# A change to a kernel

A Trainium2 kernel in raw Bass. Each change is traced through the code before it is run; then its result is given, and at the end why.

## The inputs

From the reference program:

~~~python
D_MODEL = 1024
BATCH = 1
SEQ = 512
DEPTH = 1
GRID_W = 64
CTX_LEN = 256
MLA_HEADS = 8
QK_NOPE = 64
QK_ROPE = 32
QK_DIM = QK_NOPE + QK_ROPE
V_DIM = 64
Q_LORA = 384
KV_LORA = 256
ROPE_THETA = 10000.0
Q_BLOCK = 128
F_GROUPS = 4
F_GROUP_DIM = 128
D_F = F_GROUPS * F_GROUP_DIM
OFF_Q = 0
OFF_KV = OFF_Q + Q_LORA
OFF_KPE = OFF_KV + KV_LORA
OFF_F = OFF_KPE + QK_ROPE
OFF_GA = OFF_F + D_F
OFF_GB = OFF_GA + D_MODEL
N_IN = OFF_GB + D_MODEL
N_EXPERTS = 16
D_EXPERT = 512
CAPACITY_FACTOR = 2
EPS = 1e-6
LRU_HEADS = 16
LRU_HEAD_DIM = 64
D_LRU = LRU_HEADS * LRU_HEAD_DIM
SC_GROUPS = 8
SC_GROUP_DIM = 64
D_SC = SC_GROUPS * SC_GROUP_DIM
D_MIX = D_LRU + D_SC
D_IN = 2 * D_LRU + 3 * D_SC
LRU_CONV_WIDTH = 4
SC_CONV_WIDTH = 3
RG_C = 8.0
D_FF = 3 * D_MODEL
FFN_CONV_WIDTH = 3
_drawn_inputs = setup_inputs
def setup_inputs(seed=0):
    out = dict(first_inputs(seed))
    for name, value in second_inputs(seed + 1).items():
        if name != "x":
            out[name + "_2"] = value
    return out
def setup_inputs(seed=0):
    import zlib
    import numpy as np
    out = dict(_drawn_inputs(seed))
    spreads = {}
    factors = {'ctx': 5.746,
     'c_ctx': 4.001,
     'b_mod': 3.425,
     'norm1_g': 8.0,
     'q_a_norm_g': 8.0,
     'kv_a_norm_g': 8.0,
     'w_q_up': 3.367,
     'q_norm_g': 8.0,
     'k_norm_g': 8.0,
     'norm2_g': 7.982,
     'norm1_g_2': 3.651,
     'lru_ba_2': 64.0,
     'lru_bx_2': 64.0,
     'norm2_g_2': 22.408,
     'final_g_2': 7.484,
     'lru_conv_b_2': 8.0}
    for name, (base, spread) in spreads.items():
        noise = np.random.default_rng([zlib.crc32(name.encode()), seed]).standard_normal(out[name].shape)
        drawn = base * np.exp(spread * noise) if base else spread * noise
        out[name] = __import__('jax').numpy.asarray(drawn.astype(out[name].dtype))
    for name, factor in factors.items():
        out[name] = (out[name] * factor).astype(out[name].dtype)
    return out
~~~

## The kernel

This version passes the check below. Parts that the changes do not touch are left out, as marked.

~~~python
import concourse.bass as bass
from concourse import mybir
from contextlib import ExitStack
F32 = mybir.dt.float32
F32R = mybir.dt.float32r
I32 = mybir.dt.int32
U32 = mybir.dt.uint32
ALU = mybir.AluOpType
ACT = mybir.ActivationFunctionType
AX = mybir.AxisListType
P = 128
T = 512
TC = 256
TK = T + TC
D = 1024
KD = D // P
EPS = 1e-6
# ... lines 18 to 25 left out
TT = T // P
KT = TK // P
# ... lines 28 to 49 left out
HH = H // 2
QW = HH * QK
# ... lines 52 to 82 left out
        self.bank, self.freed, self.prev = [], [], []
# ... lines 84 to 206 left out
SUM_BANKS = (7, 6)
# ... lines 208 to 210 left out
def make_plan():
# ... lines 212 to 214 left out
    p.add("ssq_x", by=("rcol_done", 1), bank=5)
# ... lines 216 to 221 left out
    p.add("ssq_cc", by=("rcol_done", 2), bank=7)
# ... lines 223 to 231 left out
    for g in range(NF):
        p.add("f", g, by=("lo_done", SPLITS["f", g] + 1), split=blocks(s1, S1_F + g * 8 * B, 8 if g < NF - 1 else 12))
        if g == 1:
            p.add("kr", by=("kr_done", 1), bank=6)
            p.add("ssq_c", by=("rcol_done", 3), bank=7)
# ... lines 237 to 255 left out
    def four_o(j, bank=None):
# ... lines 257 to 394 left out
def build(nc, stream, cols_d, x_d, ctx_d, router_d, wab_d, rope_t_d, dftc_d, ident_d, iota_d, xt_d, out):
    with ExitStack() as ctx:
# ... lines 397 to 418 left out
        eps, csil = part(24, 1), part(32, 16)
# ... lines 420 to 422 left out
        ny, rcol, kpe_s = part(136, 10), part(146, 10), part(156, KT)
        shift_r = part(168, NE)
        r2 = part(212, 10)
        root = part(208, TT)
# ... lines 427 to 500 left out
        xg = at("xg", R + 32, [P, 2, D])
        ids = at("ids", R + 126.5 + 192 / 256, [P, PAIRS], U32)
        h2t = at("h2t", R + 56, [P, TT, D])
# ... lines 504 to 506 left out
        ye_hi = at("ye_hi", R + 72, [P, D], F32R)
        ye_lo = at("ye_lo", R + 76, [P, D], F32R)
# ... lines 509 to 549 left out
        y_out = at("y_out", R + 16, [P, TT, D])
# ... lines 551 to 556 left out
        psum = nc.alloc_psum_tensor("psum", [P, 8, T], F32)
        first_pre = psum[:, PLAN.bank[TILE["rows", 0]], :]
# ... lines 559 to 592 left out
        cols_done = sem("cols_done")
# ... lines 594 to 610 left out
        rcol_done = sem("rcol_done")
# ... lines 612 to 643 left out
        root_done = sem("root_done")
# ... lines 645 to 653 left out
        freeing = {"act": freed_act, "dve": freed_dve, "lo_done": lo_done, "resid_done": resid_done,
# ... lines 655 to 657 left out
                   "rcol_done": rcol_done, "lru_b_done": lru_b_done, "gcol_done": gcol_done}
# ... lines 659 to 661 left out
        def bank(*name):
            return psum[:, PLAN.bank[TILE[name]], :]
# ... lines 664 to 800 left out
        def _(pe):
            mm = nc.tensor.matmul
            seen = [0]
            def open_tile(*name):
# ... lines 805 to 808 left out
                return psum[:, PLAN.bank[t], :]
# ... lines 810 to 827 left out
            def done(ins):
                ins.then_inc(tile_full, 1)
# ... lines 830 to 856 left out
            def idle_products(n, bank):
                for _ in range(n):
                    mm(psum[:, bank, 0:P], ones[:], ones[:], start=True, stop=True)
            def columns(o, at, src, tiles, rows=P, start=True, stop=True):
                for t in range(tiles):
                    last = mm(o[:, at + t:at + t + 1], src[:, t * P:(t + 1) * P], one[0:rows, :],
                              start=start and t == 0, stop=stop, skip_group_check=True)
                return last
            def broadcast(o, at, tiles, rows=P):
                for t in range(tiles):
                    last = mm(o[0:rows, t * P:(t + 1) * P], rcol[:, at + t:at + t + 1].to_broadcast([P, rows]), ident[:],
# ... lines 868 to 870 left out
            def wait_rcol():
                rcols[0] += 1
                pe.wait_ge(rcol_done, rcols[0])
            def row_sums(o, src, j):
                return mm(o[32 * (j % 4):32 * (j % 4) + 32, :], ones[:, 0:32], src[:, j, :], start=j < 4, stop=j >= 4)
            def sum_columns(name, rows_name, src, tiles):
                o = open_tile(name)
                pe.wait_ge(freed_act, PLAN.freed_count(TILE[rows_name]))
                for t in range(tiles):
                    last = mm(o[:, t:t + 1], src[:, t * P:(t + 1) * P], col("sel"), start=True, stop=True)
# ... lines 881 to 961 left out
            def latent_columns(k):
                o = psum[:, PLAN.bank[TILE["ssq_c"]], :]
                if k == 0:
                    pe.wait_ge(latent_sums, 4)
                for t in range(2 * k, min(2 * k + 2, TT + KT)):
                    src, at_ = (sq_q, t) if t < TT else (sq_kv, t - TT)
                    last = mm(o[:, t:t + 1], src[:, 0, at_ * P:(at_ + 1) * P], one, start=t == 0, stop=True,
# ... lines 969 to 1080 left out
            def pv_pair(h, k):
# ... lines 1082 to 1084 left out
                for s in range(2):
                    last = mm(psum[s * VD:s * VD + VD, 6 + h % 2, :], v[:, k + s, h * VD:h * VD + VD], probs[k + s][:],
# ... lines 1087 to 1120 left out
                if h + 1 < H - 1:
                    max_row(h + 1)
                if h + 2 < H:
                    head_t(h + 2)
            prob_sums(H // 2 - 1)
            att_x = lambda k: (att_hi[:, k, :], att_lo[:, k, :])
            project_two([open_tile("attn_o", j) for j in range(4)],
                        lambda i, k: weights(SPLIT0["wo"], (i * 4 + k) * B, B), att_x, SPLITS["attn", 0], 4)
            for j in range(4, KD):
                done(project(open_tile("attn_o", j), SPLIT0["wo"], j * 4 * B, B, range(4), att_x))
            added = [0]
            def acc_columns(acc):
                added[0] += KD - 2
                pe.wait_ge(sq_added, added[0])
                columns(psum[:, 7, :], 0, acc[:], TT, stop=False)
            def last_columns(norm, buf, slots):
                pe.wait_ge(sq_done, SQ0 + (norm + 1) * KD)
                columns(psum[:, 7, :], 0, buf[:, (KD - 2) % slots, :], TT, start=False).then_inc(cols_done, 1)
            def group_squares(b):
                for i in range(4):
                    pe.wait_ge(sq_done, SQ0 + KD + 4 * b + i + 1)
                    last = mm(psum[32 * i:32 * i + 32, 6, :], ones[:, 0:32], sq_8[:, 4 * b + i, :], start=b == 0, stop=b == 1)
                last.then_inc(group_summed, 1)
            def group_columns():
                pe.wait_ge(rows_copied, 2)
                for t in range(TT):
                    last = mm(psum[:, 7, t:t + 1], sum_rows[:, t * P:(t + 1) * P], col("sel"), start=True, stop=True)
                last.then_inc(cols_done, 1)
            def rstd_rows():
                wait_rcol()
                broadcast(psum[:, 6, :], 0, TT).then_inc(bc_full, 1)
            merged_x = lambda k: (m_hi[:, k, :], m_lo[:, k, :])
            project_two((open_tile("merged", 0), open_tile("merged", 1)),
                        lambda i, k: weights(SPLIT0["w_out"], (i * 8 + k) * B, B), merged_x, SPLITS["m", 0])
            lgr = open_tile("lg_rows")
            pe.wait_ge(router_g_done, 1)
            def logit_rows(b):
                pe.wait_ge(resid_done, KD + 4 * b + 4)
                for i in range(4):
                    last = mm(lgr[32 * i:32 * i + 32, :], router_g[:, 4 * b + i, :], x1[:, 4 * b + i, :],
                              start=b == 0, stop=b == 1)
                return last
            def x_tok(t, half):
                o = open_tile("x_tok", t, half)
                for k in range(4):
                    last = nc.tensor.transpose(o[:, k * P:(k + 1) * P], x1[:, half * 4 + k, t * P:(t + 1) * P], ident[:])
                done(last)
            for j in range(2, KD):
                done(project(open_tile("merged", j), SPLIT0["w_out"], j * 8 * B, B, ks, merged_x))
                if j == 5:
# ... lines 1171 to 1179 stand in the diff
                last = mm(o[:, t * NE:(t + 1) * NE], lg_sb[:, t * P:(t + 1) * P], col("sel", 0, NE), start=True, stop=True)
            done(last)
            for t, half in X_TOK[2:4]:
                x_tok(t, half)
            o = open_tile("aff_t")
            pe.wait_ge(aff_done, 1)
            for t in range(TT):
                last = nc.tensor.transpose(o[0:NE, t * P:(t + 1) * P], aff[:, t, :], ident[:])
            done(last)
            for t, half in X_TOK[4:]:
                x_tok(t, half)
            o = open_tile("work_t")
            idle_products(38, 6)
            pe.wait_ge(work_done, 1)
            for t in range(TT):
                last = nc.tensor.transpose(o[:, t * NE:(t + 1) * NE], work[:, t * P:(t + 1) * P], ident[0:NE, 0:NE])
            done(last)
            pe.wait_ge(freed_act, PLAN.freed_count(TILE["x_tok", TT - 1, 1]))
            idle_products(1, 0)
            o = open_tile("ranks")
            pe.wait_ge(tri_done, 1)
            pe.wait_ge(freed_dve, PLAN.freed_count(TILE["work_t"]))
            mm(o[:, 0:TT * NE], tri[:], chosen_t[:].rearrange("p t e -> p (t e)"), start=True, stop=False)
            for t in range(1, TT):
                last = mm(o[:, t * NE:TT * NE].rearrange("p (t e) -> p t e", e=NE), ones_r[:],
                          chosen_t[:, t - 1:t, :].to_broadcast([P, TT - t, NE]), start=False, stop=t == TT - 1)
            done(last)
            def token_ids(i):
                o = open_tile("ids", i)
                n = 2 if i < OWN_GATES else 6
                if n == 6:
                    pe.wait_ge(affs_done, 1)
                for t in range(TT):
                    pe.wait_ge(picks_done, TT * i + t + 1)
                    last = mm(o[:, 0:n], pick_tok[:, i % 4, t, :], tok_affs[:, t, i, 0:n], start=t == 0, stop=t == TT - 1)
                done(last)
            def dispatch(i, u):
                o = open_tile("xe", i, u)
                pe.wait_ge(gathered[i % 2], 16 * (i // 2 + 1))
                for k in range(4):
                    last = nc.tensor.transpose(o[:, k * P:(k + 1) * P], xg[:, i % 2, (4 * u + k) * P:(4 * u + k + 1) * P],
                                               ident[:])
                done(last)
            def gate_values(i):
                o = open_tile("gates", i)
                pe.wait_ge(affs_done, 1)
                for t in range(TT):
                    last = mm(o[:, 0:4], pick_tok[:, i % 4, t, :], tok_affs[:, t, i, 2:6], start=t == 0, stop=t == TT - 1)
                done(last)
            def onehot(i):
# ... lines 1230 to 1375 left out
            def quarter(q, behind=lambda t: None, last_half=None):
# ... lines 1377 to 1385 left out
                project_two((psum[:, 0, :], psum[:, 1, :]), lambda i, k: ww((i * KD + k) * B), bx, SPLITS["g2", 0])
                behind(1)
                for t in range(2, FFN_TILES):
                    if t == 2 * FQ:
                        bank_free(q, t)
                        bank_free(q, t + 1)
                        for k in range(FQ):
                            pe.wait_ge(lo_done, q * FQ + SPLITS["ff", 0, k] + 1)
                            for i in range(2):
                                last = mm3(psum[:, (t + i) % 5, :], ww((2 * FQ * KD + i * FQ + k) * B),
# ... lines 1396 to 1401 left out
                    if t == FFN_TILES - 1 and last_half is not None:
                        for s in range(2):
                            if s == 0:
                                bank_free(q, t)
                            for k in range(FQ):
                                tok = slice(s * FH, s * FH + FH)
                                last = mm3(psum[:, LAST_BANKS[s], 0:FH], ww((2 * FQ * KD + (KD - 1) * FQ + k) * B),
# ... lines 1409 to 1414 left out
                    o = psum[:, t % 5, :]
# ... lines 1416 to 1434 left out
            def token_tile(n):
                t, half = Y_TILES[n]
                o = psum[:, Y_BANKS[n], :]
# ... lines 1438 to 1453 left out
            def half_columns(s):
                tok = slice(s * FH, s * FH + FH)
                o = psum[:, SUM_BANKS[s], :]
                columns(o, 0, sq_acc3[:, tok], 2, stop=False)
                pe.wait_ge(sq_done, SQ0 + 4 * KD + s)
                columns(o, 0, sq_last[:, (KD - 2) % 4, tok], 2, start=False).then_inc(cols_done, 1)
# ... lines 1460 to 1475 left out
        def _(act):
# ... lines 1477 to 1493 left out
            def hi(dst, src, **kw):
                A(dst, src, ACT.Identity if "bias" in kw else ACT.Copy, **kw).then_inc(hi_done, 1)
            pres = [0]
            def hi_of_pre(dst, src, **kw):
                pres[0] += 1
                act.wait_ge(pre_done, pres[0])
                hi(dst, src, **kw)
# ... lines 1501 to 1512 left out
            def h_hi_part(j):
                hi_of_pre(h_hi[:, j, :], first_pre if j == 0 else pre[:, j % 2, :], bias=mod[:, j, 0:1])
# ... lines 1515 to 1535 left out
            for j in range(KD):
                hi_of_pre(hc_hi[:, j, :], pre[:, j % 2, 0:TC], bias=mod[:, j, 1:2])
# ... lines 1538 to 1540 left out
            def square(dst, src):
                A(dst, src, ACT.Square).then_inc(sq_done, 1)
            for j in range(QL):
                o = take("cq", j)
                square(sq_q[:, j, :], o)
                hi(cq_hi[:, j, :], o, scale=col("q_a_norm_g", j))
            for j in range(KL):
# ... lines 1548 to 1551 left out
                hi(ckv_hi[:, j, 0:T], o, scale=col("kv_a_norm_g", j))
# ... lines 1553 to 1555 left out
            for j in range(KL):
                hi(ckv_hi[:, j, T:TK], o[:, j * TC:(j + 1) * TC], scale=col("kv_a_norm_g", j))
# ... lines 1558 to 1594 left out
            for t in range(KT):
                A(v[:, t, :], take("v", t), ACT.Copy, scale=rcol[:, TT + t:TT + t + 1]).then_inc(freed_act, 1)
            def gain(name):
                return cols[0:QK, COLS[name]:COLS[name] + 1]
            def head_hi(h, part):
                if part == 0:
                    hi(q_hi[h % 2][0:QK, :], take("qT", h)[0:QK, :], scale=gain("q_gain"))
                elif part == 1:
                    hi(k_hi[h % 2][0:QK, 0:T], take("kT", h, 0)[0:QK, :], scale=gain("k_gain"))
                else:
                    hi(k_hi[h % 2][0:QK, T:TK], take("kT", h, 1)[0:QK, 0:TC], scale=gain("k_gain"))
            def max_row(h):
                A(q_hi[h % 2][QK:QK + 1, :], take("mx_row", h)[0:1, :], ACT.Copy, scale=-1.0).then_inc(freed_act, 1)
            def output(h):
                act.wait_ge(o_full, h + 1)
                r0 = (h % 2) * VD
                A(att[r0:r0 + VD, h // 2, :], psum[VD - r0:2 * VD - r0, 6 + h % 2, :], ACT.Copy).then_inc(o_raw, 1)
# ... lines 1612 to 1621 left out
            nc.scalar.preload_act_table(ACT.Exp)
            max_row(0)
            for h in range(H):
                if h + 1 < H:
                    head_hi(h + 1, 0)
                    head_hi(h + 1, 1)
                if h == 0:
                    head_hi(1, 2)
                for k in range(KT):
                    o = take("sT", h, k)
                    if h >= 1:
                        act.wait_ge(psum_done, (KT - 1) * (h - 1) + max(k, 1))
                    A(probs[k][:], o, ACT.Exp, scale=QK ** -0.5).then_inc(freed_act, 1)
                    if k == 0 and 1 <= h < H - 1:
                        head_hi(h + 1, 2)
                    if k == 1 and h >= 1:
                        output(h - 1)
                    if k == 2 and h >= 2 and h % 2 == 0:
                        output_sums(h // 2 - 1)
                    if h == H - 1 and k >= 3:
                        act.wait_ge(att_done, k - 2)
                        hi(att_hi[:, k - 3, :], att[:, k - 3, :])
                if h + 1 < H:
                    max_row(h + 1)
            output(H - 1)
            output_sums(H // 2 - 1)
            act.wait_ge(att_done, 4)
            act.dma_start(x1[:], x_d).then_inc(x_again, 16)
            hi(att_hi[:, 3, :], att[:, 3, :])
            for j in range(KD):
                split_weights(TILE["attn_o", j])
                if j >= 1:
                    hi_of_pre(m_hi[:, j - 1, :], m_tmp[:, (j - 1) % 2, :])
            hi_of_pre(m_hi[:, KD - 1, :], m_tmp[:, (KD - 1) % 2, :])
            added = [0]
            def residual_squares(names, buf, base, slots=2, part=None, acc=None):
                for j in range(KD):
                    if names is not None:
                        split_weights(TILE[names + (j,)])
                    act.wait_ge(resid_done, base + j + 1)
                    if part is not None:
                        hi(b_hi[:, j, :], x1[:, j, :], scale=col(part, j))
                    if acc is None:
                        dst = buf[:, j, :]
                    elif j == 0:
                        dst = acc[:]
                    else:
                        if j > slots:
                            act.wait_ge(sq_added, added[0] + j - slots)
                        dst = buf[:, (j - 1) % slots, :]
                    A(dst, x1[:, j, :], ACT.Square).then_inc(sq_done, 1)
                if acc is not None:
# ... lines 1674 to 1681 stand in the diff
            A(sp_z, sp_z, ACT.Exp, scale=-1.0).then_inc(act_seq, 1)
            for t, half in X_TOK:
                o = take("x_tok", t, half)
                w = slice(half * T, half * T + T)
                A(h2t[:, t, w], o, ACT.Copy, scale=rcol[:, t:t + 1]).then_inc(freed_act, 1)
            def dispatched(i, u):
                o = take("xe", i, u)
                for j in range(4):
                    k = 4 * u + j
                    ins = A(xe[:, i % 2, k, :], o[:, j * P:(j + 1) * P], ACT.Identity, bias=mod[:, 3 * KD + k, 0:1],
                            scale=a2[:, k:k + 1])
                ins.then_inc(freed_act, 1)
            nc.scalar.preload_act_table(ACT.Silu)
            for u in range(2):
                dispatched(0, u)
            for i in range(PAIRS):
                full(act, "gate_e", i)
                if i == 0:
                    act.wait_ge(slots_done, 1)
                if i >= 1:
                    act.wait_ge(act_done, i)
                A(gate_s[:], bank("gate_e", i), ACT.Silu).then_inc(silu_e, 1)
                if i + 1 < PAIRS:
                    dispatched(i + 1, 0)
                    dispatched(i + 1, 1)
                act.wait_ge(gcol_done, GATE_COLUMNS.index(i) + 1)
                for half in range(2):
                    split_weights(TILE["ye", i, half])
                    full(act, "ye", i, half)
                    hi(ye_hi[:, half * T:half * T + T], bank("ye", i, half), scale=gcol[:, i:i + 1])
            act.dma_start(wab[:], wab_d).then_inc(wab_in, 16)
            def next_part(j):
                act.wait_ge(resid_done, RES2 - KD + j + 1)
                hi(b_hi[:, j, :], x1[:, j, :], scale=col("norm1_g_2", j))
            def next_square(j):
                A(sq_8[:, j, :], x1[:, j, :], ACT.Square).then_inc(sq_done, 1)
            next_part(0)
            split_weights(TILE["combine", PAIRS - 1, 1])
            for j in range(1, 4):
                next_part(j)
            for j in range(4, KD):
                next_square(j - 4)
                next_part(j)
            for j in range(4, KD):
                next_square(j)
            split_weights(TILE["combine", PAIRS - 1, KD - 1] + 1)
            act.wait_ge(group_summed, 2)
            A(sum_rows[:], psum[:, 6, :], ACT.Copy).then_inc(rows_copied, 1)
            def lru_gates(j):
                A(lru_a[:, j, :], take("lru_r", j), ACT.Sigmoid, bias=col("lru_ba_2", j)).then_inc(freed_act, 1)
                o = take("lru_i", j)
                for s in range(2):
                    a, b = slice(s * HD, s * HD + HD), slice((1 - s) * HD, (1 - s) * HD + HD)
                    ins = A(lru_b[a, j, :], o[b, :], ACT.Sigmoid, bias=cols[a, COLS["lru_bx_2"] + j:COLS["lru_bx_2"] + j + 1])
                ins.then_inc(lru_i_done, 1)
                act.wait_ge(freed_act, PLAN.freed_count(TILE["lru_r", j]))
                A(lru_v[:, j, :], lru_a[:, j, :], ACT.Tanh, scale=c8[:, j:j + 1]).then_inc(av_done, 1)
            def lru_decay():
                for j in range(LRU):
                    A(lru_a[:, j, :], lru_a[:, j, :], ACT.Exp, scale=nc8[:, j:j + 1]).then_inc(act_seq, 1)
# ... lines 1742 to 1746 left out
                for j in range(LRU):
                    A(lru_v[:, j, :], lru_v[:, j, :], ACT.Sqrt).then_inc(mult_done, 1)
# ... lines 1749 to 1775 left out
            nc.scalar.preload_act_table(ACT.Gelu_apprx_tanh)
# ... lines 1777 to 1779 left out
            for q in range(QUARTERS):
                for i in range(FQ):
                    g = q * FQ + i
                    for half, name, acc in ((0, "ff_g", acc_g), (1, "ff_u", acc_u)):
# ... lines 1784 to 1789 left out
                        A(acc[:, g % 2, :], o, ACT.Copy, scale=wcol).then_inc(acc_done, 1)
# ... lines 1791 to 1798 left out
            nc.scalar.preload_act_table(ACT.Sqrt)
            for j in range(KD - 1):
# ... lines 1801 to 1804 left out
                A(x_gain[:, j, :], x1[:, j, :], ACT.Copy, scale=col("final_g_2", j)).then_inc(x_gain_done, 1)
# ... lines 1806 to 1811 left out
            def square_root(s):
                act.wait_ge(cols_done, 4 + s)
                A(root[:, 2 * s:2 * s + 2], psum[:, SUM_BANKS[s], 0:2], ACT.Sqrt, scale=1.0 / D, bias=eps)\
                    .then_inc(root_done, 1)
            def first_half(t):
                act.wait_ge(rcol_done, 7 + t // 2)
                act.wait_ge(y_full, (1, 2, 5, 6)[t])
                A(y_out[:, t, 0:T], psum[:, Y_BANKS[2 * t], :], ACT.Copy, scale=rcol[:, t:t + 1]).then_inc(y_act, 1)
# ... lines 1820 to 1828 left out
        def _(dve):
            V = nc.vector
            n = [0]
            def link(ins):
                n[0] += 1
                ins.then_inc(dve_seq, 1)
                dve.wait_ge(dve_seq, n[0])
            def pre_(ins):
                ins.then_inc(pre_done, 1)
            def lo(dst, src, hi_part, *name):
                dve.wait_ge(hi_done, SPLITS[name] + 1)
                return V.tensor_tensor(dst, src, hi_part.bitcast(F32), ALU.subtract)
# ... lines 1841 to 1845 left out
            V.memset(eps, EPS).then_inc(z_done, 1)
# ... lines 1847 to 1857 left out
            def modulation_b(c):
# ... lines 1859 to 1865 left out
                acc = psum[:, 7, c % 2 * 2 * B:(c % 2 + 1) * 2 * B].rearrange("p (m c) -> p m c", m=2)
# ... lines 1867 to 1873 left out
            def inverse_norms(src, n, groups):
                v_, t, y = src[:, 32:32 + n], src[:, 48:48 + n], ny[:, 0:n]
                for a, m, scale in groups:
                    link(V.tensor_scalar(v_[:, a:a + m], src[:, a:a + m], scale, EPS, ALU.mult, ALU.add))
                newton(v_, t, y, rcol[:, 0:n]).then_inc(rcol_done, 1)
            def newton(v_, t, y, r):
                link(V.tensor_scalar(t.bitcast(I32), v_.bitcast(I32), 1, None, ALU.logical_shift_right))
                link(V.tensor_scalar(y.bitcast(I32), t.bitcast(I32), -1.0, float(0x5F3759DF), ALU.mult, ALU.add))
                for i in range(3):
                    link(V.scalar_tensor_tensor(out=t, in0=v_, scalar=-0.5, in1=y, op0=ALU.mult, op1=ALU.mult))
# ... lines 1884 to 1893 left out
            def mk0(src, a, r, w):
                def f(j):
# ... lines 1896 to 1899 left out
                    dst = first_pre if w == "h" and j == 0 else pre[:, j % 2, 0:src.shape[2]]
                    return V.scalar_tensor_tensor(out=dst, in0=src[:, j, :], scalar=a[:, j:j + 1],
                                                  in1=r, op0=ALU.mult, op1=ALU.mult)
                return f
            def lo0(dst, hi_t, i, w, width):
                def f(j):
                    dve.wait_ge(hi_done, SPLITS[w, j] + 1)
                    src = first_pre if w == "h" and j == 0 else pre[:, j % 2, 0:width]
                    return V.scalar_tensor_tensor(out=dst[:, j, :], in0=src, scalar=mod[:, j, i:i + 1],
# ... lines 1909 to 1913 left out
            inverse_norms(take("ssq_x"), 4, [(0, 4, 1.0 / D)])
# ... lines 1915 to 1920 left out
            inverse_norms(take("ssq_cc"), 2, [(0, 2, 1.0 / D)])
# ... lines 1922 to 1924 left out
            def latent_lo(dst, src, hi_part, gain, *name):
                dve.wait_ge(hi_done, SPLITS[name] + 1)
                V.scalar_tensor_tensor(out=dst, in0=src, scalar=gain, in1=hi_part.bitcast(F32), op0=ALU.mult,
                                       op1=ALU.subtract).then_inc(lo_done, 1)
            sums = [0]
            def latent_sum(dst, src, squares):
                dve.wait_ge(sq_done, 5 + squares)
                V.tensor_tensor(dst, dst, src, ALU.add).then_inc(latent_sums, 1)
# ... lines 1933 to 1954 left out
            def rotary_keys():
# ... lines 1956 to 1965 left out
                src, sin = view(k_raw[:, 0:TT, :]), view(rope_k[:, TT:2 * TT, :])
                for t in range(TT):
                    ins = V.tensor_tensor(k_sw[:, t, :, :, :], src[:, t, :, ::-1, :], sin[:, t, :, :, :], ALU.mult)
# ... lines 1969 to 1977 left out
            dve.wait_ge(rcol_done, 3)
            V.tensor_tensor(r2, rcol, rcol, ALU.mult)
# ... lines 1980 to 1996 left out
            def q_sums(half):
                v_ = bank("uq", half, 0)[:, QW:QW + TT * HH]
                for t in range(TT):
# ... lines 2000 to 2003 left out
                    ins = V.tensor_reduce(v_[:, t * HH:(t + 1) * HH], sqs_q[:, n % 2, :].rearrange("p (h d) -> p h d", h=HH),
# ... lines 2005 to 2008 left out
                link(V.tensor_tensor(v_.rearrange("p (t h) -> p t h", h=HH), v_.rearrange("p (t h) -> p t h", h=HH),
                                     rows_of(r2), ALU.mult))
                link(V.tensor_scalar(v_, v_, 1.0 / QK, EPS, ALU.mult, ALU.add))
                link(newton(v_, bank("uq", half, 0)[:, QW + 32:QW + 32 + TT * HH], qk_y[:, 0:TT * HH],
                            r_q[:, half, :, :].rearrange("p t h -> p (t h)")))
                link(V.tensor_tensor(r_q[:, half, :, :], r_q[:, half, :, :], rows_of(rcol), ALU.mult))
# ... lines 2015 to 2065 left out
            link(V.tensor_scalar(ks_v[:], ks_v[:], 1.0 / QK, EPS, ALU.mult, ALU.add))
# ... lines 2067 to 2069 left out
            link(V.tensor_tensor(r_nope, r_k[:], rcol[:, TT:TT + KT].unsqueeze(2).to_broadcast([P, KT, H]), ALU.mult))
# ... lines 2071 to 2096 left out
            def head_output(h):
                dve.wait_ge(o_raw, h + 1)
                r0 = (h % 2) * VD
                V.tensor_tensor(att[r0:r0 + VD, h // 2, :], psum[r0:r0 + VD, 6 + h % 2, :], att[r0:r0 + VD, h // 2, :],
                                ALU.add).then_inc(o_sum, 1)
            def pair_output(j, s):
# ... lines 2103 to 2106 left out
                link(V.reciprocal(r[:], r[:]))
# ... lines 2108 to 2112 left out
            head_lo(0)
            four_gate(5)
            maxima(0, gate_behind)
            four_gate(7)
            free(V.tensor_copy(shift_r, take("shift_r")[:, 0:NE]))
            for h in range(H):
                if h + 1 < H:
                    head_lo(h + 1)
                    maxima(h + 1)
                if h >= 1:
                    head_output(h - 1)
                if h >= 2:
                    pair_output(h // 2 - 1, h % 2)
            for j in range(3):
                lo(att_lo[:, j, :], att[:, j, :], att_hi[:, j, :], "attn", j).then_inc(lo_done, 1)
            head_output(H - 1)
            for s in range(2):
                pair_output(H // 2 - 1, s)
            lo(att_lo[:, 3, :], att[:, 3, :], att_hi[:, 3, :], "attn", 3).then_inc(lo_done, 1)
            link(V.scalar_tensor_tensor(out=a2, in0=mod[:, 4 * KD:5 * KD, 0], scalar=1.0, in1=col("norm2_g", 0, KD),
                                        op0=ALU.add, op1=ALU.mult))
            link(V.memset(router_g[:], 0.0))
            V.tensor_tensor(router_g[:, :, 0:NE], router[:], a2.unsqueeze(2).to_broadcast([P, KD, NE]), ALU.mult).then_inc(router_g_done, 1)
            for j in range(KD + 1):
                if j < KD:
                    o = take("attn_o", j)
                    if j >= 2:
                        dve.wait_ge(lo_done, SPLITS["m", j - 2] + 1)
                    free(V.tensor_tensor(m_tmp[:, j % 2, :], o, ga[:, j, :], ALU.mult))
                    dve.wait_ge(freed_dve, PLAN.freed_count(TILE["attn_o", j]))
                    pre_(V.tensor_tensor(m_tmp[:, j % 2, :], m_tmp[:, j % 2, :], gbf[:, j, :], ALU.add))
                if j >= 1:
                    lo(m_lo[:, j - 1, :], m_tmp[:, (j - 1) % 2, :], m_hi[:, j - 1, :], "m", j - 1).then_inc(lo_done, 1)
            def residual(j, name, base, scale=None):
                o = take(*name)
                if scale is None:
                    ins = V.tensor_tensor(x1[:, j, :], o, x1[:, j, :], ALU.add)
                else:
                    ins = V.scalar_tensor_tensor(out=x1[:, j, :], in0=o, scalar=scale, in1=x1[:, j, :],
                                                 op0=ALU.mult, op1=ALU.add)
                ins.then_inc(resid_done, 1)
            nrms, added = [0], [0]
            def add_square(norm, j, acc, buf, slots):
                if not 1 <= j < KD - 1:
                    return
                dve.wait_ge(sq_done, SQ0 + norm * KD + j + 1)
                V.tensor_tensor(acc[:], acc[:], buf[:, (j - 1) % slots, :], ALU.add).then_inc(sq_added, 1)
                added[0] += 1
                dve.wait_ge(sq_added, added[0])
            def inverse():
# ... lines 2163 to 2168 stand in the diff
            def rstd_kept():
                link(V.tensor_copy(rstd_s[:], rstd_rows()))
                return rstd_s[:]
            def low_part(part, k, gain):
                dve.wait_ge(hi_done, SPLITS[part, k] + 1)
                V.scalar_tensor_tensor(out=b_lo[:, k, :], in0=x1[:, k, :], scalar=col(gain, k),
                                       in1=b_hi[:, k, :].bitcast(F32), op0=ALU.mult, op1=ALU.subtract)\
                    .then_inc(lo_done, 1)
            def next_residual(j):
                residual(j, ("combine", PAIRS - 1, j), RES2 - KD, mod[:, 5 * KD + j, 0:1])
            def next_low(k):
                low_part("g", k, "norm1_g_2")
            def residual_parts(name, base, gain, part, scale_of, summed=lambda k: None):
                for j in range(KD + 1):
                    if j < KD:
                        residual(j, name + (j,), base, scale_of(j))
                    if j >= 1:
                        low_part(part, j - 1, gain)
                        summed(j - 1)
            lam = col("lru_lambda_2", 0, LRU)
            link(V.tensor_scalar(sp_s, lam, -1.0, None, ALU.mult))
            V.tensor_tensor(sp_z, lam, sp_s, ALU.max).then_inc(sp_done, 1)
            dve.wait_ge(x_again, 16)
            V.memset(ones_row[:], 1.0)
            V.tensor_copy(ones_r[:], ones[:])
            V.tensor_copy(tok_affs[:, :, :, 0:2], col("tok", 0, 2 * TT).rearrange("p (t c) -> p t c", c=2).unsqueeze(2)
                          .to_broadcast([P, TT, PAIRS, 2]))
            V.memset(slots_r[:].bitcast(F32), 0.0)
            V.memset(pair_r[:].bitcast(F32), 0.0)
            V.tensor_tensor_scan(tri[:], ones[:], ident[:], 0.0, ALU.mult, ALU.add).then_inc(tri_done, 1)
# ... lines 2199 to 2205 stand in the diff
            link(V.tensor_tensor(aff[:], aff[:], shift_r.unsqueeze(1).to_broadcast([P, TT, NE]), ALU.add))
            link(V.tensor_reduce(aff_m[:], aff[:], AX.X, ALU.max))
            V.tensor_tensor(aff[:], aff[:], aff_m[:].unsqueeze(2).to_broadcast([P, TT, NE]), ALU.subtract).then_inc(logit_max, 1)
            dve.wait_ge(aff_exp, 1)
            link(V.tensor_reduce(aff_s[:], aff[:], AX.X, ALU.add))
            link(V.reciprocal(aff_s[:], aff_s[:]))
            V.tensor_tensor(aff[:], aff[:], aff_s[:].unsqueeze(2).to_broadcast([P, TT, NE]), ALU.mult).then_inc(aff_done, 1)
            o = take("aff_t")[0:NE, :]
            for r in range(CAP // 8):
                src = o if r == 0 else work[:]
                link(V.max(top8[:], src))
                ins = V.match_replace(out=work[:], in_to_replace=top8[:], in_values=src, imm_value=-1.0)
                if r == 0:
                    free(ins)
                    dve.wait_ge(freed_dve, PLAN.freed_count(TILE["aff_t"]))
                elif r < CAP // 8 - 1:
                    link(ins)
                else:
                    ins.then_inc(work_done, 1)
            free(V.tensor_scalar(chosen_t[:].rearrange("p t e -> p (t e)"), take("work_t")[:, 0:TT * NE], 0.0, None, ALU.is_lt))
            dve.wait_ge(freed_dve, PLAN.freed_count(TILE["work_t"]))
            free(V.tensor_tensor(slots_tok[:].rearrange("p t e -> p (t e)"), take("ranks")[:, 0:TT * NE],
                                 chosen_t[:].bitcast(F32).rearrange("p t e -> p (t e)"), ALU.mult))
            dve.wait_ge(freed_dve, PLAN.freed_count(TILE["ranks"]))
            def picks(i):
                if i >= 4:
                    full(dve, "gates" if i - 4 < OWN_GATES else "ids", i - 4)
                for t in range(TT):
                    V.tensor_tensor(pick_tok[:, i % 4, t, :].rearrange("p (e c) -> p e c", e=2),
                                    slots_tok[:, t, 2 * i:2 * i + 2].unsqueeze(2).to_broadcast([P, 2, CAP]),
                                    iota[:].unsqueeze(1).to_broadcast([P, 2, CAP]), ALU.is_equal).then_inc(picks_done, 1)
            def combined(i, j):
                residual(j, ("combine", i, j), 0, mod[:, 5 * KD + j, 0:1])
            def token_ids(i):
                o = take("ids", i)
                if i >= OWN_GATES:
                    gate_columns(i, o[:, 2:6])
                V.tensor_copy(ids[:, i:i + 1], o[:, 0:1]).then_inc(ids_done, 1)
            def gate_columns(i, o):
                V.tensor_reduce(gcol[0:CAP, i:i + 1], o[0:CAP, 0:2], AX.X, ALU.add)
                V.tensor_reduce(gcol[CAP:P, i:i + 1], o[CAP:P, 2:4], AX.X, ALU.add).then_inc(gcol_done, 1)
            def places(i):
                if i < OWN_GATES:
                    gate_columns(i, take("gates", i))
                free(V.tensor_scalar(place[:, i % 2, :], take("onehot", i), col("slot"), None, ALU.is_equal))
            picks(0)
            token_ids(0)
            picks(1)
            token_ids(1)
            dve.wait_ge(work_done, 1)
# ... lines 2256 to 2277 left out
            link(V.reciprocal(sp_s2, sp_s2))
# ... lines 2279 to 2325 left out
            inverse()
# ... lines 2327 to 2382 left out
                link(V.tensor_tensor_scan(lru_v[:, j, :], lru_a[:, j, :], lru_b[:, j, :], 0.0, ALU.mult, ALU.add))
            for j in range(LRU + 1):
                if j < LRU:
                    o = take("lru_gate", j)
                    V.tensor_tensor(o, o, rstd, ALU.mult).then_inc(gl_in, 1)
                if j >= 1:
                    k = j - 1
                    o = bank("lru_gate", k)
                    dve.wait_ge(gl_done, k + 1)
                    pre_(V.tensor_tensor(o, o, lru_v[:, k, :], ALU.mult))
                    lo(ylru_lo[:, k, :], o, ylru_hi[:, k, :], "y_lru", k).then_inc(lo_done, 1)
            residual_parts(("mix_o",), RES2, "norm2_g_2", "g2", lambda j: None,
                           lambda k: add_square(2, k, sq_acc2, sq_2, 4))
            inverse()
            rstd = rstd_kept()
            cw = COLS["ffn_conv_w_2"]
            for q in range(QUARTERS):
                for i in range(FQ + 1):
                    if i < FQ:
                        g = q * FQ + i
                        for half, name, acc in ((0, "ff_g", acc_g), (1, "ff_u", acc_u)):
                            tap = lambda k: cols[:, cw + half * 3 * FF + k * FF + g:cw + half * 3 * FF + k * FF + g + 1]
                            o = take(name, q, i)
                            V.tensor_tensor(o, o, rstd, ALU.mult).then_inc(ffz_done, 1)
                            dve.wait_ge(acc_done, 2 * g + half + 1)
                            a = acc[:, g % 2, :]
                            link(V.scalar_tensor_tensor(out=a[:, 1:T], in0=o[:, 0:T - 1], scalar=tap(1), in1=a[:, 1:T],
                                                        op0=ALU.mult, op1=ALU.add))
                            done_sem = (accg_done, accu_done)[half]
                            V.scalar_tensor_tensor(out=a[:, 2:T], in0=o[:, 0:T - 2], scalar=tap(0), in1=a[:, 2:T],
                                                   op0=ALU.mult, op1=ALU.add).then_inc(done_sem, 1)
                        dve.wait_ge(accu_done, g + 1)
                        dve.wait_ge(glu_done, g + 1)
                        if g >= 2:
                            p = SPLITS["ff", (g - 2) // FQ, (g - 2) % FQ]
                            dve.wait_ge(lo_done, p + 1)
                        pre_(V.tensor_tensor(ff_pre[:, g % 2, :], acc_u[:, g % 2, :], ff_gl[:, g % 2, :], ALU.mult))
                    if i >= 1:
                        g = q * FQ + i - 1
                        lo(ff_lo[:, i - 1, :], ff_pre[:, g % 2, :], ff_hi[:, i - 1, :], "ff", q, i - 1).then_inc(lo_done, 1)
                if q == 0:
                    V.tensor_scalar(diag_g[:], ident[:], col("final_g_2", KD - 1), None, ALU.mult).then_inc(diag_done, 1)
                for j in range(KD if q < QUARTERS - 1 else KD - 1):
                    residual(j, ("ff_o", q, j), RES2 + (1 + q) * KD)
                    if q == QUARTERS - 1:
                        add_square(3, j, sq_acc3, sq_last, 4)
            def half_residual(s):
                dve.wait_ge(tile_full, TILE["ff_o", QUARTERS - 1, KD - 1] + 1 + s)
                tok = slice(s * FH, s * FH + FH)
                V.tensor_tensor(x1[:, KD - 1, tok], psum[:, LAST_BANKS[s], 0:FH], x1[:, KD - 1, tok], ALU.add)\
                    .then_inc(resid_done, 1)
# ... lines 2434 to 2448 stand in the diff
                V.tensor_scalar(y_out[:, t, T:D], psum[:, Y_BANKS[2 * t + 1], :], rcol[:, t:t + 1], None, ALU.mult)\
                    .then_inc(y_dve, 1)
            half_residual(0)
            half_inverse(0)
            half_residual(1)
            second_half(0)
            second_half(1)
            half_inverse(1)
            second_half(2)
            second_half(3)
def kernel(**inputs):
    import numpy as np
    import concourse.bacc as bacc
    from concourse.bass_utils import run_bass_kernel_spmd as run
    a = {k: np.ascontiguousarray(v) for k, v in inputs.items()}
    f = np.float32
    def tiles(w, m=B):
        k, n = w.shape
        return w.reshape(k // P, P, n // m, m).transpose(1, 2, 0, 3).reshape(P, -1)
    def rows(w):
        return w.reshape(-1, P, w.shape[1]).transpose(1, 0, 2).reshape(P, -1)
    def pad(parts, total):
        out = np.zeros((P, total), f)
        for off, p in parts:
            out[:, off:off + p.shape[1]] = p
        return out
    tt = np.arange(T)
    ang = 2 * np.pi * ((tt[:, None] * tt[None, :]) % T) / T
    norm = 1.0 / np.sqrt(T * P)
    dft = rows(np.concatenate([np.cos(ang[:, :FH + 1]), -np.sin(ang[:, 1:FH])], axis=1).astype(f))
    cc = np.arange(P)
    angc = 2 * np.pi * ((cc[:, None] * cc[None, :]) % P) / P
    dftc = np.concatenate([np.cos(angc) * norm, np.sin(angc) * norm], axis=1).astype(f)
    nfreq = ROPE // 4
    inv = (1.0 / (f(10000.0) ** (np.arange(nfreq, dtype=f) / f(nfreq)))).astype(f)
    rope = np.zeros((ROPE, 2, T), f)
    for axis, pos in enumerate((tt // 64, tt % 64)):
        an = (pos.astype(f)[:, None] * inv[None, :]).astype(f)
        an = np.concatenate([an, an], axis=1).T
        rope[axis * 16:axis * 16 + 16, 0] = np.cos(an)
        rope[axis * 16:axis * 16 + 16, 1] = np.sin(an)
    swap = (np.arange(ROPE) // 16) * 16 + (np.arange(ROPE) + 8) % 16
    sign = np.where(np.arange(ROPE) % 16 < 8, -1.0, 1.0).astype(f)
    rope_t = np.zeros((P, 2 * TT + 4, ROPE), f)
    rope_t[:, :TT] = rope[:, 0].T.reshape(TT, P, ROPE).transpose(1, 0, 2)
    rope_t[:, TT:2 * TT] = (rope[:, 1].T * sign).reshape(TT, P, ROPE).transpose(1, 0, 2)
    for i, name in enumerate(("q_norm_g", "k_norm_g")):
        rope_t[:, 2 * TT + 2 * i] = a[name][0][NOPE:]
        rope_t[:, 2 * TT + 2 * i + 1] = a[name][0][NOPE:][swap]
    iota = np.broadcast_to(np.arange(1, CAP + 1, dtype=f), (P, CAP))
    w_mod = a["w_mod"][0]
    mod_a = [w_mod[k * P:(k + 1) * P, base + q * 2 * P:base + (q + 1) * 2 * P]
             for q in range(4) for base in (0, D) for k in range(KD)]
# ... lines 2502 to 2578 left out
    out = nc.dram_tensor("out", (P, TT, D), F32, kind="ExternalOutput").ap()
    xt = nc.dram_tensor("xt", (T, D), F32, kind="Internal").ap()
# ... lines 2581 to 2583 left out
    return y.transpose(1, 0, 2).reshape(1, T, D)
~~~

## The check

Each version is built for the chip and then run in the instruction-level simulator with its race detector on. The run must end, and the outputs must be finite and agree with the reference within bounds. A version can fail by a data race, a semaphore race, a deadlock, NaN or inf, wrong values, a read of memory that it has not written, or a refusal by the build. The simulator fills memory that was never written with NaN and refuses most reads of bytes that still belong to an earlier tile.

## Change 1, to the kernel above

~~~diff
--- before.py
+++ after.py
@@ -1171,9 +1171,9 @@
                     logit_rows(0)
             acc_columns(sq_acc)
             x_tok(0, 0)
+            done(logit_rows(1))
             last_columns(0, sq, 2)
             rcols[0] += 1
-            done(logit_rows(1))
             x_tok(0, 1)
             o = open_tile("logits")
             for t in range(TT):
@@ -1674,8 +1674,12 @@
                     added[0] += KD - 2
                 if names is not None:
                     split_weights(TILE[names + (KD - 1,)] + 1)
+            nc.scalar.preload_act_table(ACT.Sqrt)
             residual_squares(("merged",), sq, KD, acc=sq_acc)
             A(lg_sb[:], take("lg_rows"), ACT.Copy).then_inc(rows_copied, 1)
+            act.wait_ge(cols_done, 1)
+            A(root[:], psum[:, 7, 0:TT], ACT.Sqrt, scale=1.0 / D, bias=eps).then_inc(root_done, 1)
+            nc.scalar.preload_act_table(ACT.Exp)
             act.wait_ge(logit_max, 1)
             A(aff[:], aff[:], ACT.Exp).then_inc(aff_exp, 1)
             act.wait_ge(sp_done, 1)
@@ -2163,6 +2167,15 @@
                 nrms[0] += 1
                 dve.wait_ge(cols_done, nrms[0])
                 inverse_norms(psum[:, 7, :], TT, [(0, TT, 1.0 / D)])
+            def root_inverse(src, n_, at_, roots):
+                v_, t_, y = src[:, 32:32 + n_], src[:, 48:48 + n_], ny[:, at_:at_ + n_]
+                V.tensor_scalar(v_, src[:, 0:n_], 1.0 / D, EPS, ALU.mult, ALU.add)
+                dve.wait_ge(root_done, roots)
+                link(V.reciprocal(y, root[:, at_:at_ + n_]))
+                link(V.scalar_tensor_tensor(out=t_, in0=v_, scalar=-0.5, in1=y, op0=ALU.mult, op1=ALU.mult))
+                link(V.tensor_tensor(t_, t_, y, ALU.mult))
+                V.scalar_tensor_tensor(out=rcol[:, at_:at_ + n_], in0=t_, scalar=1.5, in1=y, op0=ALU.add, op1=ALU.mult)\
+                    .then_inc(rcol_done, 1)
             def rstd_rows():
                 dve.wait_ge(bc_full, nrms[0] - 1)
                 return psum[:, 6, :]
@@ -2199,7 +2212,9 @@
             for j in range(KD):
                 residual(j, ("merged", j), KD, mod[:, 2 * KD + j, 0:1])
                 add_square(0, j, sq_acc, sq, 2)
-            inverse()
+            nrms[0] += 1
+            dve.wait_ge(cols_done, nrms[0])
+            root_inverse(psum[:, 7, :], TT, 0, 1)
             dve.wait_ge(rcol_done, 4)
             lg = take("logits")[:, 0:TT * NE].rearrange("p (t e) -> p t e", t=TT)
             link(V.tensor_tensor(aff[:], lg, rcol[:, 0:TT].unsqueeze(2).to_broadcast([P, TT, NE]), ALU.mult))
@@ -2434,15 +2449,7 @@
             def half_inverse(s):
                 nrms[0] += 1
                 dve.wait_ge(cols_done, nrms[0])
-                src = psum[:, SUM_BANKS[s], :]
-                v_, t_, y = src[:, 32:34], src[:, 48:50], ny[:, 2 * s:2 * s + 2]
-                dve.wait_ge(root_done, s + 1)
-                V.tensor_scalar(v_, src[:, 0:2], 1.0 / D, EPS, ALU.mult, ALU.add)
-                link(V.reciprocal(y, root[:, 2 * s:2 * s + 2]))
-                link(V.scalar_tensor_tensor(out=t_, in0=v_, scalar=-0.5, in1=y, op0=ALU.mult, op1=ALU.mult))
-                link(V.tensor_tensor(t_, t_, y, ALU.mult))
-                V.scalar_tensor_tensor(out=rcol[:, 2 * s:2 * s + 2], in0=t_, scalar=1.5, in1=y, op0=ALU.add, op1=ALU.mult)\
-                    .then_inc(rcol_done, 1)
+                root_inverse(psum[:, SUM_BANKS[s], :], 2, 2 * s, s + 2)
             def second_half(t):
                 dve.wait_ge(rcol_done, 7 + t // 2)
                 dve.wait_ge(y_full, (3, 4, 7, 8)[t])
~~~

### Trace

1. The diff, hunk by hunk.
- Hunk 1 (PE): `done(logit_rows(1))` moves ahead of `last_columns(0, sq, 2)`. Touches `tile_full`, `resid_done`, `sq_done`, `cols_done`, the bank of `lg_rows` and bank 7.
- Hunk 2 (ACT): adds a Sqrt table preload, `act.wait_ge(cols_done, 1)`, a Sqrt reading `psum[:, 7, 0:TT]` into `root[:]` with `root_done` +1, and an Exp preload.
- Hunk 3 (DVE): new `root_inverse`. It reads `src[:, 0:n_]`, writes `src[:, 32:..]` and `src[:, 48:..]` in PSUM, uses `ny`, `root`, `rcol`, waits on `root_done`, increments `rcol_done`.
- Hunk 4 (DVE): the first `inverse()` becomes `nrms[0] += 1`, a wait on `cols_done`, and `root_inverse(psum[:, 7, :], TT, 0, 1)`.
- Hunk 5 (DVE): the body of `half_inverse(s)` becomes `root_inverse(psum[:, SUM_BANKS[s], :], 2, 2 * s, s + 2)`; banks 7 and 6.

2. Hunk 1, tile order. Before: `x_tok(0, 0)`, `logit_rows(1)`, `x_tok(0, 1)` raise `tile_full` in that order. After: the same order, since `last_columns` raises `cols_done` and not `tile_full`. The plan's tile counts still match.

3. Hunk 1, a cycle? `logit_rows(1)` waits `resid_done >= KD + 4 + 4 = 16`. DVE raises that in the loop `residual(j, ("merged", j), ...)`, j = 0..7, which needs only the merged tiles and, in `add_square` for j = 1..6, `sq_done`. `last_columns(0, ...)` waits `sq_done >= SQ0 + 8`, the eighth square, which ACT issues after `resid_done >= base + 7 + 1 = 16`. The moved wait is therefore met no later than the one it now precedes. Neither wait depends on the other matmul group.

4. Hunk 2, ACT waits. Order on ACT: eight squares, copy of `lg_rows` to `lg_sb`, wait `cols_done >= 1`, Sqrt, wait `logit_max >= 1`. PE reaches `last_columns` after `logit_rows(1)`, needing only `sq_done`, already raised. DVE raises `logit_max` after `rcol_done >= 4` and `take("logits")`; the logits matmuls read `lg_sb`, whose copy precedes the new wait. DVE needs `root_done >= 1`, which ACT raises before it waits on `logit_max`. The chain runs cols_done, root_done, rcol_done, logit_max with no edge back.

5. Count of `cols_done`. Value 1: `last_columns(0, ...)`; 2: `group_columns`; 3: the sums for the norm after `mix_o` (call left out); 4 and 5: `half_columns(s)`, matching `act.wait_ge(cols_done, 4 + s)`. On DVE `nrms[0]` becomes 1 in hunk 4 as it did inside `inverse()`, so `rstd_rows` and later waits keep their values.

6. Count of `root_done`. New Sqrt: 1. `square_root(0)`: 2. `square_root(1)`: 3. The waits are `roots` = 1, then s + 2 = 2 and 3. All increments come from ACT, each behind a distinct `cols_done` value. Each wait has one increment that meets it.

7. Operands and first reads. `root = part(208, TT)` holds 4 columns, 208..211, below `r2` at 212. The Sqrt writes all four before `V.reciprocal(y, root[...])`, ordered by `dve.wait_ge(root_done, roots)`. `eps` was written by `V.memset(eps, EPS)` at the start, and ACT has since waited on DVE semaphores such as `resid_done`. The form of the activation equals that in `square_root`: fp32 PSUM input, SBUF output, pointer bias. Bank 7 columns 0..3 are written by `acc_columns` and `last_columns` before `cols_done` reaches 1. Each DVE instruction takes one PSUM input at most, `src[:, 0:n_]`, `v_` or `t_`. The value is y·(1.5 − 0.5·v·y²) with y = 1/sqrt(v): one Newton step on the table's root, accurate enough.

8. Old `half_inverse` against new `root_inverse`. The removed block read:
`dve.wait_ge(root_done, s + 1)` then `V.tensor_scalar(v_, src[:, 0:2], 1.0 / D, EPS, ...)`.
The new function reads:
`V.tensor_scalar(v_, src[:, 0:n_], 1.0 / D, EPS, ...)` then `dve.wait_ge(root_done, roots)`.
The wait has moved behind the first instruction that touches the bank.

9. First call, bank 7, n_ = 4. ACT: `act.wait_ge(cols_done, 1)`, then reads bank 7 columns 0..3 on all 128 partitions. DVE: `dve.wait_ge(cols_done, 1)`, then reads columns 0..3 and writes columns 32..35 of bank 7 on all 128 partitions. Does anything order the two? Both are released by the one increment on the last matmul of `last_columns`. ACT's preceding instructions wait on `resid_done` 16 and on the `lg_rows` tile; neither is raised by the `tensor_scalar`. The `tensor_scalar` carries no increment, and its only preceding wait is `cols_done`. The `root_done` wait comes after it. The two accesses are unordered.

10. Do disjoint columns help? The Trainium skill, "PSUM — Partial Sum Buffer", states that any two different engines on one bank and quadrant collide, whether they touch the same bytes or disjoint columns, reads against reads included, and that guarding goes by bank and quadrant rather than by address. Here the bytes written (32..35) differ from those ACT reads (0..3), but the bank is the same and all four quadrants are covered by both. This is a bank conflict between ScalarE and VectorE.

11. The later calls. `half_inverse(0)`: DVE waits `cols_done >= 4` and touches bank 7 columns 0..1 and 32..33; `square_root(0)` waits `cols_done >= 4` and reads `psum[:, 7, 0:2]`. `half_inverse(1)`: the same at value 5 on bank 6. The removed wait kept these pairs apart; both are now unordered in the same manner as step 9.

12. Same-engine read of `v_`. The `tensor_scalar` is not linked, and `v_` is read by the `scalar_tensor_tensor` two instructions later. Between them stands `link(V.reciprocal(...))`, an instruction and a wait on its completion. The Trainium skill, "VectorE: DVE Perf Modes", states that one intervening DVE instruction removes the stale read. The wait on the reciprocal's completion also covers the earlier `tensor_scalar` on DVE, and that closes it.

13. Reuse. Does `square_root(0)` overwrite `root` while the first reciprocal reads it? It waits `cols_done >= 4`, far behind `rcol_done` 4, which ACT follows through `logit_max`. Does PE rewrite bank 7 under the Sqrt? `rcol_done` 4 now follows `root_done` 1, so every bank-7 release that followed `rcol_done` 4 also follows the Sqrt. The plan's bank lines for `logits` and `x_tok` are left out.

14. Weighing. Counts, values, first reads and the wait graph close in steps 2 to 7, 12 and 13. The one fault is the unordered pair on a PSUM bank: first ACT's Sqrt of `psum[:, 7, 0:TT]` against DVE's `tensor_scalar` into `src[:, 32:36]` after `cols_done` 1, then the same pair twice at the end. The lack of order holds on every schedule. The remaining doubt is whether the detector tracks PSUM by bank or by byte, since the written bytes are disjoint from those ACT reads. The forecast is a data race by bank conflict on bank 7.

Verdict before the run: it fails with a data race (chance of passing: 22 in 100).

### Result

The version failed with a data race.

~~~text
PsumBankConflict: PSUM bank conflict (core 0): Activation READ(psum) and the earlier DVE WRITE(psum) both use PSUM bank 7, partitions 0-31, and nothing orders them: the earlier instruction is DVE instruction #585 and engine Activation is only synchronized with DVE instructions through #584.
Prior Instruction I-10012 : DVE TensorScalarPtr wait:S[cols_done]>=1 out=[dt.float32@psum_set+3616:[[4096, 128], [1, 4]]] in=[dt.float32@psum_set+3584:[[4096, 128], [1, 4]], 0.0009765625, 0.000001] op0=AluOpType.mult reverse0=False op1=AluOpType.add reverse1=False apply_transpose=False is_tensor_scalar_addr=False is_scalar_tensor_tensor=False is_tensor_tensor_scan=False negate_second_output=False 
Current Instruction I-8021 : ACT Activation wait:S[cols_done]>=1 out=[dt.float32@small_60_set+208:[[256, 128], [1, 4]]] in=[dt.float32@psum_set+3584:[[4096, 128], [1, 4]], dt.float32@small_60_set+24:[[256, 128], [1, 1]], 0.0009765625, 0] func=ActivationFunctionType.Sqrt  update:S[root_done]++1
~~~

## Trying a fix

Step 9 found this fault: DVE instruction #585, the `tensor_scalar` writing psum at +3616, and ACT's Sqrt reading +3584, both behind `cols_done` 1, in bank 7. A repair must put the `root_done` wait before that write; inside `root_inverse` this also mends both calls named in step 11.

~~~diff
--- before.py
+++ after.py
@@ -2170,6 +2170,6 @@
             def root_inverse(src, n_, at_, roots):
                 v_, t_, y = src[:, 32:32 + n_], src[:, 48:48 + n_], ny[:, at_:at_ + n_]
+                dve.wait_ge(root_done, roots)
                 V.tensor_scalar(v_, src[:, 0:n_], 1.0 / D, EPS, ALU.mult, ALU.add)
-                dve.wait_ge(root_done, roots)
                 link(V.reciprocal(y, root[:, at_:at_ + n_]))
                 link(V.scalar_tensor_tensor(out=t_, in0=v_, scalar=-0.5, in1=y, op0=ALU.mult, op1=ALU.mult))
~~~

With the wait first, every access by DVE to the bank follows the completion of ACT's Sqrt, for banks 7 and 6 alike. This is the order that the removed body of `half_inverse` had. ACT raises `root_done` after `cols_done` alone, so no cycle arises and the counts 1, 2 and 3 stay. The linked reciprocal still stands between the write and the read of `v_`. What remains is a second fault hidden in left-out lines, such as a later user of bank 7 or of `root`. Chance of passing: 86 in 100.

The patched version passed the check.

The patched version passed with the wait first at all three calls; it was not run on a chip. The patch cures the fault and gives up only the forbidden overlap. "A repair must put the `root_done` wait before that write" is too strong: making ACT wait for DVE would also order the pair. "After `cols_done` alone" omits ACT's program order: the squares and the `lg_rows` copy come first, without a cycle.

## Why change 1 failed

The rule that decides the case is from the Trainium skill, "PSUM — Partial Sum Buffer": two engines on one bank and quadrant collide even at disjoint columns. The old `half_inverse` held the same `tensor_scalar` safely because its `root_done` wait came first.

A chip would be harmed whenever the two accesses overlap in time: the same page gives a `PSUM_COLLISION` error and mostly wrong data for colliding reads (not run on a chip).

The trace in hindsight. Step 9 found the unordered pair on bank 7, and step 10 applied the bank rule to it. The message settles the doubt in step 14: between two engines such as ACT and DVE the detector goes by PSUM bank and quadrant, not by byte. The further conflicts that step 11 names, on banks 7 and 6, were not reached by the failing run, and the places where ACT calls `square_root` are left out, so nothing shown settles whether another wait ordered those pairs; the moved wait orders them in any case. Step 5 (the third `cols_done` increment) and step 13 (banks of `logits` and `x_tok`) rested on left-out lines; the patch leaves those places unchanged.

To carry over. When inline code is folded into a shared helper, check that each wait that guards a PSUM bank still stands ahead of the first access to that bank. If two of TensorE, ScalarE and VectorE touch one bank and quadrant, something must order the two accesses even where the columns are disjoint; a semaphore value that releases both does not.
